# A change to a kernel

A Trainium2 kernel in Tile. Each change is traced through the code before it is run; then its result is given, and at the end why.

## The reference

~~~python
import numpy as np
def setup_inputs():
    B, S, H = (8, 2048, 2560)
    return {'scores': np.random.randn(B, S, S).astype(np.float32), 'values': np.random.randn(B, S, H).astype(np.float32)}
def reference(scores, values):
    best_j = np.argmax(scores, axis=2)
    B, S, H = values.shape
    b_idx = np.arange(B)[:, None]
    gathered = values[b_idx, best_j, :].copy()
    out = np.zeros_like(values)
    np.add.at(out, (b_idx, best_j, slice(None)), gathered)
    return out.astype(np.float32)
import numpy as _np_drawn
_drawn = setup_inputs
def setup_inputs():
    _np_drawn.random.seed(108825833)
    return _drawn()
~~~

## The kernel

This version passes the check below.

~~~python
from contextlib import ExitStack
import concourse.bass as bass
import concourse.tile as tile
from concourse import bass_utils, mybir
from concourse._compat import with_exitstack
FP32 = mybir.dt.float32
BF16 = mybir.dt.bfloat16
INT32 = mybir.dt.int32
P = 128
@with_exitstack
def kernel_body(
    ctx: ExitStack,
    tc: tile.TileContext,
    scores: bass.AP,
    values: bass.AP,
    out: bass.AP,
):
    nc = tc.nc
    B, S, S2 = scores.shape
    _, _, H = values.shape
    assert S == S2
    NT = S // P
    CH = min(512, S)
    NC = S // CH
    NB = 8
    BIG = float(1 << 24)
    values_flat = values.rearrange("b s h -> (b s) h")
    consts = ctx.enter_context(tc.tile_pool(name="consts", bufs=1))
    spool = ctx.enter_context(tc.tile_pool(name="spool", bufs=7))
    mpool = ctx.enter_context(tc.tile_pool(name="mpool", bufs=4))
    small = ctx.enter_context(tc.tile_pool(name="small", bufs=4))
    cntp = ctx.enter_context(tc.tile_pool(name="cntp", bufs=2))
    idxp = ctx.enter_context(tc.tile_pool(name="idxp", bufs=2))
    psum_c = ctx.enter_context(tc.tile_pool(name="psum_c", bufs=1, space=bass.MemoryType.PSUM))
    psum_t = ctx.enter_context(tc.tile_pool(name="psum_t", bufs=2, space=bass.MemoryType.PSUM))
    ones_bf = consts.tile([P, 1], BF16)
    nc.vector.memset(ones_bf[:], 1.0)
    ident1 = consts.tile([1, 1], FP32)
    nc.vector.memset(ident1[:], 1.0)
    iota_i = consts.tile([P, NT], INT32)
    nc.gpsimd.iota(iota_i[:], pattern=[[P, NT]], base=0, channel_multiplier=1)
    iota_f = consts.tile([P, NT], FP32)
    nc.vector.tensor_copy(iota_f[:], iota_i[:])
    vbig = consts.tile([P, NB * H], FP32)
    nc.vector.memset(vbig[:], 0.0)
    vslot = 0
    for b in range(B):
        cnt_chunks = []
        for c in range(NC):
            cnt_psum = psum_c.tile([1, CH], FP32, name=f"cnt_psum{c}")
            cnt_chunks.append(cnt_psum)
        for t in range(NT):
            s_tile = spool.tile([P, S], FP32)
            nc.sync.dma_start(out=s_tile[:], in_=scores[b, t * P:(t + 1) * P, :])
            negmax = small.tile([P, 1], FP32)
            nc.vector.tensor_reduce(
                out=negmax[:],
                in_=s_tile[:],
                axis=mybir.AxisListType.X,
                op=mybir.AluOpType.max,
                negate=True,
            )
            mask = mpool.tile([P, S], BF16)
            nc.scalar.activation(
                out=mask[:],
                in_=s_tile[:],
                func=mybir.ActivationFunctionType.Sign,
                bias=negmax[:, 0:1],
                scale=1.0,
            )
            for c in range(NC):
                nc.tensor.matmul(
                    out=cnt_chunks[c][:],
                    lhsT=ones_bf[:],
                    rhs=mask[:, c * CH:(c + 1) * CH],
                    start=(t == 0),
                    stop=(t == NT - 1),
                )
        counts_row = small.tile([1, S], FP32)
        for c in range(NC):
            nc.vector.tensor_copy(
                out=counts_row[0:1, c * CH:(c + 1) * CH], in_=cnt_chunks[c][:]
            )
        cnt_t_psum = psum_t.tile([P, NT], FP32)
        for t in range(NT):
            nc.tensor.transpose(
                out=cnt_t_psum[:, t:t + 1],
                in_=counts_row[0:1, t * P:(t + 1) * P],
                identity=ident1[:],
            )
        cnt_sb = cntp.tile([P, NT], FP32)
        nc.vector.tensor_scalar_add(cnt_sb[:], cnt_t_psum[:], float(S))
        m0big = idxp.tile([P, NT], FP32, name="m0big")
        nc.vector.tensor_scalar(
            out=m0big[:],
            in0=cnt_sb[:],
            scalar1=0.0,
            scalar2=BIG,
            op0=mybir.AluOpType.is_equal,
            op1=mybir.AluOpType.mult,
        )
        idx_f = idxp.tile([P, NT], FP32, name="idx_f")
        nc.vector.scalar_tensor_tensor(
            out=idx_f[:],
            in0=m0big[:],
            scalar=float(b * S),
            in1=iota_f[:],
            op0=mybir.AluOpType.add,
            op1=mybir.AluOpType.add,
        )
        idx_i = idxp.tile([P, NT], INT32, name="idx_i")
        nc.vector.tensor_copy(idx_i[:], idx_f[:])
        for t in range(NT):
            v_tile = vbig[:, vslot * H:(vslot + 1) * H]
            vslot = (vslot + 1) % NB
            nc.gpsimd.indirect_dma_start(
                out=v_tile,
                out_offset=None,
                in_=values_flat[:, :],
                in_offset=bass.IndirectOffsetOnAxis(ap=idx_i[:, t:t + 1], axis=0),
                bounds_check=B * S - 1,
                oob_is_err=False,
            )
            if t % 8 < 3:
                nc.vector.tensor_scalar(
                    out=v_tile,
                    in0=v_tile,
                    scalar1=cnt_sb[:, t:t + 1],
                    scalar2=None,
                    op0=mybir.AluOpType.mult,
                )
            else:
                nc.scalar.activation(
                    out=v_tile,
                    in_=v_tile,
                    func=mybir.ActivationFunctionType.Copy,
                    bias=0.0,
                    scale=cnt_sb[:, t:t + 1],
                )
            nc.sync.dma_start(out=out[b, t * P:(t + 1) * P, :], in_=v_tile)
_INS = ['scores', 'values']
_OUTS = [((8, 2048, 2560), 'float32')]
def kernel(**inputs):
    import numpy as _np
    import concourse.bacc as _bacc
    import concourse.tile as _tile
    from concourse import mybir as _mybir
    from concourse.bass_utils import run_bass_kernel_spmd as _run
    nc = _bacc.Bacc("TRN2", target_bir_lowering=False, num_devices=1)
    arrays, args = {}, []
    for name in _INS:
        a = _np.ascontiguousarray(inputs[name])
        if a.dtype.kind in "iu":
            a = a.astype(_np.int64)
        arrays[f"in_{name}_dram"] = a
        args.append(nc.dram_tensor(f"in_{name}_dram", a.shape, _mybir.dt.from_np(a.dtype), kind="ExternalInput").ap())
    for i, (shape, dtype) in enumerate(_OUTS):
        dt = _mybir.dt.from_np(_np.dtype(dtype))
        args.append(nc.dram_tensor(f"out_{i}_dram", shape, dt, kind="ExternalOutput").ap())
    with _tile.TileContext(nc) as tc:
        kernel_body(tc, *args)
    r = _run(nc, [arrays], core_ids=[0])
    got = tuple(r.results[0][f"out_{i}_dram"] for i in range(len(_OUTS)))
    return got[0]
~~~

## The check

Each version is built for the chip and then run in the instruction-level simulator with its race detector on. The run must end, and the outputs must be finite and agree with the reference within bounds. A version can fail by a data race, a semaphore race, a deadlock, NaN or inf, wrong values, a read of memory that it has not written, or a refusal by the build. The simulator fills memory that was never written with NaN and refuses most reads of bytes that still belong to an earlier tile. Tile gives a tile its slot at its first write; tiles of one tag take their slots in the order in which the code first writes them, while other ready work may be reordered; a deadlock over slots is found when the kernel is built.

## Change 1, to the kernel above

~~~diff
--- before.py
+++ after.py
@@ -1,3 +1,4 @@
+import copy
 from contextlib import ExitStack
 import concourse.bass as bass
 import concourse.tile as tile
@@ -6,7 +7,22 @@
 FP32 = mybir.dt.float32
 BF16 = mybir.dt.bfloat16
 INT32 = mybir.dt.int32
+U32 = mybir.dt.uint32
+ALU = mybir.AluOpType
 P = 128
+def copy_rows(nc, out, in_, idx, bound):
+    eng = nc.gpsimd
+    n, h = out.shape
+    src = eng.lower_ap_dma(in_, for_indirect_dma=True)
+    dst = eng.lower_ap_dma(out, for_indirect_dma=True)
+    ind = eng.lower_ap_dma(idx, for_indirect_dma=True)
+    src = copy.replace(src[0], dynamic_ap_info=mybir.DynamicAccessPatternInfo(
+        actual_ap=[[h, n], [1, h]], indirect_dim_max_index=in_.shape[0],
+        offset_expr=[mybir.DynamicAccessPatternOffsetExpr(
+            aff_expr=mybir.DynamicAccessPatternOffsetExprAffExpr(arg_id=1, kind="IndirectArgId"), coef=h)]))
+    ins = mybir.InstDMACopy(name=nc.get_next_instruction_name(), engine=mybir.EngineType.Pool, queue="qPoolDynamic",
+                            mode="Copy", oob_is_err=False, ins=[src, ind[0], mybir.RegisterAccess(regref=bound.name, dtype=mybir.dt.int32)], outs=[dst[0]])
+    return eng.add_instruction(ins)
 @with_exitstack
 def kernel_body(
     ctx: ExitStack,
@@ -20,124 +36,73 @@
     _, _, H = values.shape
     assert S == S2
     NT = S // P
-    CH = min(512, S)
-    NC = S // CH
-    NB = 8
+    last_row = nc.gpsimd.to_reg(B * S - 1)
     BIG = float(1 << 24)
     values_flat = values.rearrange("b s h -> (b s) h")
+    out_flat = out.rearrange("b s h -> (b s) h")
     consts = ctx.enter_context(tc.tile_pool(name="consts", bufs=1))
-    spool = ctx.enter_context(tc.tile_pool(name="spool", bufs=7))
-    mpool = ctx.enter_context(tc.tile_pool(name="mpool", bufs=4))
+    spool = ctx.enter_context(tc.tile_pool(name="spool", bufs=8))
+    vpool = ctx.enter_context(tc.tile_pool(name="vpool", bufs=6))
     small = ctx.enter_context(tc.tile_pool(name="small", bufs=4))
-    cntp = ctx.enter_context(tc.tile_pool(name="cntp", bufs=2))
     idxp = ctx.enter_context(tc.tile_pool(name="idxp", bufs=2))
-    psum_c = ctx.enter_context(tc.tile_pool(name="psum_c", bufs=1, space=bass.MemoryType.PSUM))
-    psum_t = ctx.enter_context(tc.tile_pool(name="psum_t", bufs=2, space=bass.MemoryType.PSUM))
-    ones_bf = consts.tile([P, 1], BF16)
-    nc.vector.memset(ones_bf[:], 1.0)
-    ident1 = consts.tile([1, 1], FP32)
-    nc.vector.memset(ident1[:], 1.0)
+    psum_c = ctx.enter_context(tc.tile_pool(name="psum_c", bufs=2, space=bass.MemoryType.PSUM))
     iota_i = consts.tile([P, NT], INT32)
     nc.gpsimd.iota(iota_i[:], pattern=[[P, NT]], base=0, channel_multiplier=1)
-    iota_f = consts.tile([P, NT], FP32)
-    nc.vector.tensor_copy(iota_f[:], iota_i[:])
-    vbig = consts.tile([P, NB * H], FP32)
-    nc.vector.memset(vbig[:], 0.0)
-    vslot = 0
+    row_f = consts.tile([P, NT], FP32)
+    nc.vector.tensor_copy(row_f[:], iota_i[:])
+    lane_i = consts.tile([P, P], INT32)
+    nc.gpsimd.iota(lane_i[:], pattern=[[1, P]], base=0, channel_multiplier=0)
+    lane_f = consts.tile([P, P], FP32)
+    nc.vector.tensor_copy(lane_f[:], lane_i[:])
+    zrow = consts.tile([P, H], FP32)
+    nc.vector.memset(zrow[:], 0.0)
     for b in range(B):
-        cnt_chunks = []
-        for c in range(NC):
-            cnt_psum = psum_c.tile([1, CH], FP32, name=f"cnt_psum{c}")
-            cnt_chunks.append(cnt_psum)
+        cnt_ps = psum_c.tile([P, NT], FP32)
         for t in range(NT):
             s_tile = spool.tile([P, S], FP32)
             nc.sync.dma_start(out=s_tile[:], in_=scores[b, t * P:(t + 1) * P, :])
-            negmax = small.tile([P, 1], FP32)
-            nc.vector.tensor_reduce(
-                out=negmax[:],
-                in_=s_tile[:],
-                axis=mybir.AxisListType.X,
-                op=mybir.AluOpType.max,
-                negate=True,
-            )
-            mask = mpool.tile([P, S], BF16)
-            nc.scalar.activation(
-                out=mask[:],
-                in_=s_tile[:],
-                func=mybir.ActivationFunctionType.Sign,
-                bias=negmax[:, 0:1],
-                scale=1.0,
-            )
-            for c in range(NC):
-                nc.tensor.matmul(
-                    out=cnt_chunks[c][:],
-                    lhsT=ones_bf[:],
-                    rhs=mask[:, c * CH:(c + 1) * CH],
-                    start=(t == 0),
-                    stop=(t == NT - 1),
-                )
-        counts_row = small.tile([1, S], FP32)
-        for c in range(NC):
-            nc.vector.tensor_copy(
-                out=counts_row[0:1, c * CH:(c + 1) * CH], in_=cnt_chunks[c][:]
-            )
-        cnt_t_psum = psum_t.tile([P, NT], FP32)
+            mx = small.tile([P, 8], FP32)
+            nc.vector.max(out=mx[:], in_=s_tile[:])
+            am = small.tile([P, 8], U32)
+            nc.vector.max_index(out=am[:], in_max=mx[:], in_values=s_tile[:])
+            lo = small.tile([P, 1], U32)
+            nc.vector.tensor_single_scalar(out=lo[:], in_=am[:, 0:1], scalar=P - 1, op=ALU.bitwise_and)
+            hi = small.tile([P, 1], U32)
+            nc.vector.tensor_single_scalar(out=hi[:], in_=am[:, 0:1], scalar=7, op=ALU.logical_shift_right)
+            oh_lo = small.tile([P, P], BF16)
+            nc.vector.tensor_scalar(out=oh_lo[:], in0=lane_f[:], scalar1=lo[:, 0:1], scalar2=None, op0=ALU.is_equal)
+            oh_hi = small.tile([P, NT], BF16)
+            nc.vector.tensor_scalar(out=oh_hi[:], in0=lane_f[:, 0:NT], scalar1=hi[:, 0:1], scalar2=None, op0=ALU.is_equal)
+            nc.tensor.matmul(out=cnt_ps[:], lhsT=oh_lo[:], rhs=oh_hi[:], start=(t == 0), stop=(t == NT - 1))
+        cnt = idxp.tile([P, NT], FP32)
+        nc.vector.tensor_copy(cnt[:], cnt_ps[:])
+        def row_list(name, op, c):
+            big = idxp.tile([P, NT], FP32, name=name + "_big")
+            nc.vector.tensor_scalar(out=big[:], in0=cnt[:], scalar1=c, scalar2=BIG, op0=op, op1=ALU.mult)
+            rf = idxp.tile([P, NT], FP32, name=name + "_f")
+            nc.vector.scalar_tensor_tensor(out=rf[:], in0=big[:], scalar=float(b * S), in1=row_f[:], op0=ALU.add, op1=ALU.add)
+            ri = idxp.tile([P, NT], INT32, name=name + "_i")
+            nc.vector.tensor_copy(ri[:], rf[:])
+            return ri
+        one_i = row_list("one", ALU.not_equal, 1.0)
+        zero_i = row_list("zero", ALU.is_gt, 0.0)
+        many_i = row_list("many", ALU.is_lt, 2.0)
         for t in range(NT):
-            nc.tensor.transpose(
-                out=cnt_t_psum[:, t:t + 1],
-                in_=counts_row[0:1, t * P:(t + 1) * P],
-                identity=ident1[:],
-            )
-        cnt_sb = cntp.tile([P, NT], FP32)
-        nc.vector.tensor_scalar_add(cnt_sb[:], cnt_t_psum[:], float(S))
-        m0big = idxp.tile([P, NT], FP32, name="m0big")
-        nc.vector.tensor_scalar(
-            out=m0big[:],
-            in0=cnt_sb[:],
-            scalar1=0.0,
-            scalar2=BIG,
-            op0=mybir.AluOpType.is_equal,
-            op1=mybir.AluOpType.mult,
-        )
-        idx_f = idxp.tile([P, NT], FP32, name="idx_f")
-        nc.vector.scalar_tensor_tensor(
-            out=idx_f[:],
-            in0=m0big[:],
-            scalar=float(b * S),
-            in1=iota_f[:],
-            op0=mybir.AluOpType.add,
-            op1=mybir.AluOpType.add,
-        )
-        idx_i = idxp.tile([P, NT], INT32, name="idx_i")
-        nc.vector.tensor_copy(idx_i[:], idx_f[:])
-        for t in range(NT):
-            v_tile = vbig[:, vslot * H:(vslot + 1) * H]
-            vslot = (vslot + 1) % NB
+            v_tile = vpool.tile([P, H], FP32)
             nc.gpsimd.indirect_dma_start(
-                out=v_tile,
-                out_offset=None,
-                in_=values_flat[:, :],
-                in_offset=bass.IndirectOffsetOnAxis(ap=idx_i[:, t:t + 1], axis=0),
-                bounds_check=B * S - 1,
-                oob_is_err=False,
-            )
-            if t % 8 < 3:
-                nc.vector.tensor_scalar(
-                    out=v_tile,
-                    in0=v_tile,
-                    scalar1=cnt_sb[:, t:t + 1],
-                    scalar2=None,
-                    op0=mybir.AluOpType.mult,
-                )
-            else:
-                nc.scalar.activation(
-                    out=v_tile,
-                    in_=v_tile,
-                    func=mybir.ActivationFunctionType.Copy,
-                    bias=0.0,
-                    scale=cnt_sb[:, t:t + 1],
-                )
-            nc.sync.dma_start(out=out[b, t * P:(t + 1) * P, :], in_=v_tile)
+                out=v_tile[:], out_offset=None, in_=values_flat[:, :],
+                in_offset=bass.IndirectOffsetOnAxis(ap=many_i[:, t:t + 1], axis=0),
+                bounds_check=B * S - 1, oob_is_err=False)
+            copy_rows(nc, out[b, t * P:(t + 1) * P, :], values_flat[:, :], one_i[:, t:t + 1], last_row)
+            nc.gpsimd.indirect_dma_start(
+                out=out_flat[:, :], out_offset=bass.IndirectOffsetOnAxis(ap=zero_i[:, t:t + 1], axis=0),
+                in_=zrow[:], in_offset=None,
+                bounds_check=B * S - 1, oob_is_err=False)
+            nc.scalar.activation(out=v_tile[:], in_=v_tile[:], func=mybir.ActivationFunctionType.Copy, bias=0.0, scale=cnt[:, t:t + 1])
+            nc.gpsimd.indirect_dma_start(
+                out=out_flat[:, :], out_offset=bass.IndirectOffsetOnAxis(ap=many_i[:, t:t + 1], axis=0),
+                in_=v_tile[:], in_offset=None,
+                bounds_check=B * S - 1, oob_is_err=False)
 _INS = ['scores', 'values']
 _OUTS = [((8, 2048, 2560), 'float32')]
 def kernel(**inputs):
~~~

### Trace

1. The diff, hunk by hunk.
 - Imports and `copy_rows`: a hand-built `InstDMACopy` on Pool, DRAM source through an index, DRAM destination `out[b, t*P:(t+1)*P, :]`, bound in register `last_row`.
 - Pools: `spool` 8, new `vpool` 6, `psum_c` 2; `mpool`, `cntp`, `psum_t` and the persistent `vbig` go, with its memset.
 - Constants: `row_f`, `lane_f`, `zrow` (zeroed).
 - Counting: `max`, `max_index`, `lo`, `hi`, two one-hots and one matmul per tile into `cnt_ps` [128,16].
 - Lists: `one_i`, `zero_i`, `many_i`.
 - Output: gather into `v_tile`, row copy, zero scatter, scale on ScalarE, scatter of `v_tile`.

2. Is the count right? `lo = am & 127`, `hi = am >> 7`. For argmax 0, lo=0 and hi=0; for 1000, lo=104 and hi=7; for 2047, lo=127 and hi=15. The matmul contracts over the 128 score rows: `cnt_ps[l, h]` adds one for each row with (lo,hi)=(l,h). Column h, partition l is row h*128+l, the same layout as `row_f` (pattern step 128, channel multiplier 1). One-hots 0 and 1 are exact in BF16 and counts accumulate in fp32. This closes on `lhsT=oh_lo[:], rhs=oh_hi[:]`.

3. Does accumulation stay intact? Trip t=0 has start true, t=7 neither flag, t=15 stop true. The output is 64 bytes per partition, in one bank, and two slots of `cnt_ps` make two banks. The Trainium skill's PSUM page says that the first matmul must clear the bits of its bank; only one group uses the bank until `tensor_copy(cnt[:], cnt_ps[:])` reads it. The next batch takes the other slot. Closed.

4. Are the new vector operands legal? `lane_f` is fp32 with a [P,1] uint32 pointer scalar; the Trainium skill's Vector engine page says that a pointer scalar may have any 1, 2 or 4-byte dtype and is converted on load. Values up to 127 are exact. The bit operations read and write uint32. `max` writes eight values, which `max_index` reads after it. All four tiles are fully written before being read. No refusal follows from the printed lines.

5. Do the three lists partition the rows? For cnt=0: `one` gives BIG, `zero` is in range, `many` gives BIG. For cnt=1: only `one` is in range. For cnt=3: only `many` is. Every row is in exactly one list. With b=7 the last good index is 7*2048+2047=16383, equal to `B * S - 1`. BIG is 16777216, so masked indices exceed the bound and are skipped, though additions above 2^24 may round by one. Values therefore close on `bounds_check=B * S - 1`.

6. Space. `spool`: 8 × 8192 = 65536 bytes; `vpool`: 6 × 10240 = 61440; `zrow` 10240; the small tags add a few KiB. The total is far below about 208 KiB. Closed.

7. Are writes to `out` ordered? Three DMAs touch each row block: the row copy, the zero scatter and the `many` scatter. The first two read `values_flat` and `zrow`, which nobody overwrites. Their real rows are disjoint by step 5. The scatters name the whole `out_flat`, so tracked accesses to the same tensor are put in order. The order of the hand-built instruction rests on its `ins` and `outs`, which list the source, index, register and destination. Whether the builder tracks a raw instruction just like its own is not printed; the three lists being disjoint leaves no byte written twice even then.

8. Is `copy_rows` well formed? `out` has n=128, h=2560; `actual_ap` is [[2560,128],[1,2560]] with coefficient 2560, so index r starts at element r*2560. The bound is 16383. Source and destination are both DRAM, which a DMA can reach; the index is in SBUF. DMA on Pool is software-generated, where the Trainium skill places indirect copies. Whether every field is accepted by the builder cannot be settled here; a remaining risk only.

9. Who writes `v_tile` before ScalarE reads it? The lines are:
 `v_tile = vpool.tile([P, H], FP32)`, then the gather with `many_i[:, t:t + 1]`, `bounds_check=B * S - 1, oob_is_err=False`, then `nc.scalar.activation(out=v_tile[:], in_=v_tile[:], ...)`.
 Trip b=0, t=0: 2048 draws over 2048 rows give about 37% with count 0, 37% with count 1 and 26% with count 2 or more. So around 34 of the 128 partitions have an index in range. The other 94 or so have an index near 16777216 and are skipped. No memset of `v_tile` appears.

10. Does an earlier writer fill those partitions? In the old code `nc.vector.memset(vbig[:], 0.0)` gave every byte of the eight regions a value, and later skipped rows kept finite data of the same persistent tile. That line is gone. The new `vpool` slots are separate from `zrow`, the only zeroed buffer. At t=0 to t=5 the six slots are fresh, so skipped partitions have never been written. At t=6 the slot is reused, and skipped partitions still hold the bytes of the tile of t=0.

11. Does the read cover skipped partitions? The activation takes `v_tile[:]`, 128 partitions by 2560 elements, without regard to `many_i`. It reads about 94 × 2560 elements that nobody wrote, at the first trip. The final scatter skips these rows, so NaN would not reach `out`; the cnt of 0 or 1 does not clean a NaN either. The read itself is the fault, present on every schedule because ScalarE depends on the gather and nothing else writes the tile.

12. Other reads: `zrow[:]` is wholly written; `cnt[:, t:t + 1]` is wholly written by the copy from PSUM; `many_i` has two slots per tag and lives through its batch. These close.

13. Weighing. Counting, lists, space and output disjointness hold. The certain fault is the ScalarE read of the partitions that the bounds-checked gather left unwritten, met in batch 0 at t=0, before any slot reuse. A refusal of the hand-built DMA would come earlier but no printed line shows one. NaN on the way is the consequence of the same read and ranks after it. The forecast is a read of unwritten memory.

Verdict before the run: it reads memory that it has not written, or goes out of bounds (chance of passing: 8 in 100).

### Result

The version produced NaN or inf.

~~~text
NonfiniteError: v_tile_346 has 243200 nan elements, 74.21875%
~~~

## Trying a fix

Steps 9 to 11 found it: the 243200 NaN elements of `v_tile_346` are 95 partitions of 2560, 74.21875% of 128 partitions, near step 9's 94. A repair must write every partition of each `v_tile` before its gather; only there are reused slots covered too.

~~~diff
--- before.py
+++ after.py
@@ -90,4 +90,5 @@
         for t in range(NT):
             v_tile = vpool.tile([P, H], FP32)
+            nc.vector.memset(v_tile[:], 0.0)
             nc.gpsimd.indirect_dma_start(
                 out=v_tile[:], out_offset=None, in_=values_flat[:, :],
~~~

The memset writes all 128 by 2560 elements of each new tile, and the gather waits for it, so skipped partitions hold 0.0 when ScalarE scales them. Space is unchanged. The memset becomes the first write, which takes the slot after the previous tile's last scatter; no cycle of waits follows. The remaining risk is ordering or value trouble in the hand-built row copy, which the first failure may have hidden. Chance of passing: 85 in 100.

The patched version passed the check.

The patched version, not run on a chip, passed with a memset ahead of each gather: the skipped partitions are defined. It gives up nothing of the change but adds 128 VectorE memsets, each from the seventh on waiting for its slot's earlier uses. The sentence that a repair must write every partition before the gather, and that "only there are reused slots covered too", is false: the gather could take an unmasked row list, `row_f` plus `b * S` cast to INT32, and so write all 128 partitions of every tile.

## Why change 1 failed

The check fills memory never written with NaN, and, as the 95 NaN partitions bear out, a gather with `oob_is_err=False` leaves the partitions of its skipped rows untouched. Before the change, `nc.vector.memset(vbig[:], 0.0)` on one persistent tile protected the reads of `v_tile` after the gather.

The last scatter uses the same `many_i` and skips the same rows, and the activation scales each partition by its own count, so garbage would not reach `out` on a chip (not run).

The trace in hindsight. Steps 9 to 11 decided it, and they hold: skipped gather rows, no memset, a read of all 128 partitions. The check reported the read as NaN, which step 13 ranked after a plain read of unwritten memory. The message does not say which trip its tile belongs to.

Steps 7 and 8 rested on unprinted behaviour of the builder for the hand-built copy. The patched version keeps `copy_rows` unchanged, so this check accepts it, with nothing settled about a chip.

To carry over. Where a gather may skip rows, check that every partition a later instruction reads has been written in that tile, by the gather or by an earlier write. A persistent, zeroed buffer that becomes a rotating pool tile loses that earlier write.
